# A change to a kernel

A Trainium2 kernel in raw Bass. Each change is traced through the code before it is run; then its result is given, and at the end why.

## The inputs

From the reference program:

~~~python
D_MODEL = 1024
BATCH = 1
SEQ = 256
DEPTH = 2
HEAD_DIM = 64
N_HEADS = D_MODEL // HEAD_DIM
N_HEADS_A = N_HEADS // 4
N_HEADS_B = N_HEADS // 4
N_HEADS_C = N_HEADS - N_HEADS_A - N_HEADS_B
WIDTH_A = N_HEADS_A * HEAD_DIM
WIDTH_B = N_HEADS_B * HEAD_DIM
WIDTH_C = N_HEADS_C * HEAD_DIM
DIFF_DIM = HEAD_DIM // 2
ROPE_THETA = 500000.0
ROPE_FRACTION = 4
Q_BLOCK = 128
MOBA_BLOCK = 256
MOBA_TOPK = 3
MOBA_Q_CHUNK = 32
DILATED_PATTERNS = ((128, 1), (512, 4), (2048, 16))
SW_BLOCK = 128
D_FF = ((8 * D_MODEL // 3 + 255) // 256) * 256
CONV_WIDTH = 3
EPS = 1e-6
NEG_INF = -1e30
DEPTH_2 = 1
SSM_WIDTH = D_MODEL // 2
SSM_GROUP = 16
SSM_GROUPS = SSM_WIDTH // SSM_GROUP
SSM_STATE = 64
DT_MIN = 1e-3
DT_MAX = 1e-1
ATTN_HEADS = 8
ATTN_KV_HEADS = 2
ATTN_WIDTH = ATTN_HEADS * HEAD_DIM
IDX_HEADS = 8
IDX_DIM = 32
TOPK_MAX = 256
ROPE_THETA_2 = 10000.0
NEG_BIG = -1e30
PEER_HEADS = 8
PEER_KEYS = 128
PEER_EXPERTS = PEER_KEYS * PEER_KEYS
PEER_KEY_DIM = 128
PEER_TOPK = 16
def setup_inputs(seed=0):
    out = dict(first_inputs(seed))
    for name, value in second_inputs(seed + 1).items():
        if name != "x":
            out[name + "_2"] = value
    return out
def setup_inputs(seed=0):
    import zlib
    import numpy as np
    out = dict(_drawn_inputs(seed))
    spreads = {}
    factors = {'a_re_2': 200.0,
     'norm_f_g_2': 22.961,
     'a_im_2': 32.4,
     'log_dt_2': 34.992,
     'b_re_2': 35.432,
     'b_im_2': 35.992,
     'c_re_2': 38.952,
     'c_im_2': 38.976}
    for name, (base, spread) in spreads.items():
        noise = np.random.default_rng([zlib.crc32(name.encode()), seed]).standard_normal(out[name].shape)
        drawn = base * np.exp(spread * noise) if base else spread * noise
        out[name] = __import__('jax').numpy.asarray(drawn.astype(out[name].dtype))
    for name, factor in factors.items():
        out[name] = (out[name] * factor).astype(out[name].dtype)
    return out
~~~

## The kernel

This version passes the check below. Parts that the changes do not touch are left out, as marked.

~~~python
import math
from contextlib import ExitStack
import numpy as np
import concourse.bass as bass
from concourse import mybir
F32 = mybir.dt.float32
F32R = mybir.dt.float32r
I32 = mybir.dt.int32
U32 = mybir.dt.uint32
BF16 = mybir.dt.bfloat16
ALU = mybir.AluOpType
ACTF = mybir.ActivationFunctionType
AX = mybir.AxisListType.X
EPS = 1e-6
NEG = -1e30
TAKEN = -3e38
# ... lines 17 to 25 left out
K_ID, K_IOTA, K_MC, K_MD, K_CA, K_SA, K_CI, K_SI, K_INV, K_T = 0, 128, 256, 768, 1280, 1344, 1408, 1440, 1472, 1484
# ... lines 27 to 38 left out
    def up(self, *events):
        self.n += self.step
        for ev in events:
            self.values[ev] = self.n
        return self.sem
# ... lines 44 to 46 left out
    def wait_ge(self, signal, *events):
        if not events:
            value = signal.n
        elif self.counting:
            value = 0
        else:
            value = max(signal.values[ev] for ev in events)
        if value > self.met.get(signal.name, 0):
            self.met[signal.name] = value
            self.e.wait_ge(signal.sem, value)
class Count:
    def then_inc(self, sem, n):
        return self
# ... lines 60 to 65 left out
def tcols(t):
    return slice(t * 128, (t + 1) * 128)
ALLC = slice(0, 256)
def program(nc, x_d, pos_d, consts_d, smalls_d, win_d, wout_d, wup_d, wdown_d, rows_d, wu_d, wqkv_d, wqk_d, wga_d, wsm_d,
            wglu_d, wsu_d, wau_d, wout2_d, wpq_d, keys_d, ut_d, vt_d, out_d, spill_d):
    with ExitStack() as ctx:
        def scoped(where, name, n, dt=F32):
            return where.enter_context(nc.sbuf_tensor(name, [128, n], dt))
# ... lines 74 to 83 left out
        tab_s = scoped(early, "tab", 8192)
# ... lines 85 to 100 left out
        gates = scoped(sc_2, "gates", 4096)[:, :].rearrange("p (t n) -> p t n", t=2)
        proj = scoped(sc_2, "proj", 2128)[:, :].rearrange("p (t n) -> p t n", t=2)
        uT = scoped(sc_2, "uT", 1024)[:, :].rearrange("p (i t) -> p i t", i=4)
        qT2 = scoped(sc_2, "qT2", 2304)[:, :].rearrange("p (k t) -> p k t", k=9)
        ssb = scoped(sc_2, "ssb", 2560)[:, :]
        BT = scoped(sc_2, "BT", 1024)[:, :].rearrange("p (j i s) -> p j i s", j=2, i=4)
        cw = scoped(sc_2, "cw", 1024)[:, :]
        gy = scoped(sc_2, "gy", 1024)[:, :].rearrange("p (i t) -> p i t", i=4)
        ssv = scoped(sc_2, "ssv", 1536)[:, :]
# ... lines 110 to 117 left out
        banks = [ctx.enter_context(nc.psum_tensor(f"bank{i}", [128, 512], F32)) for i in range(8)]
        def signal(name, step=1):
            return Signal(ctx.enter_context(nc.semaphore(name)), name, step)
        pe_out, act_out, dve_out, pool_out = [signal(n) for n in ("pe_out", "act_out", "dve_out", "pool_out")]
# ... lines 122 to 127 left out
        plan, first = [], {}
# ... lines 129 to 159 left out
        held, halves_of, before, halved = [], [], {}, {}
# ... lines 161 to 210 left out
        def unit_pair(i, k, kt, cols):
            return [w.rearrange("p (k c) -> p k c", k=kt)[:, k, cols] for w in (high_of(i), low_of(i))]
# ... lines 213 to 215 left out
        hTh = hh[:, :].rearrange("p (k t) -> p k t", k=8)
# ... lines 217 to 226 left out
        def con(c, n):
            return con_s[:, c - 128:c - 128 + n]
        def sml(c, n):
            return sml_s[:, c:c + n]
        def hT(k, cols):
            return hTh[:, k, cols], hTl[:, k, cols]
        iota = con(K_IOTA, 128)
        maskC = con(K_MC, 512).rearrange("p (t k) -> p t k", t=2)
# ... lines 235 to 254 left out
        m8 = stat(8)
# ... lines 256 to 272 left out
        for t in range(2):
            for h in range(4):
                o = 64 * (h % 2)
                maps1.append((t + 1, qkT[o:o + 64, 4 + h // 2, tcols(t)], qkT[o:o + 64, 6 + h // 2, 0:128 * t + 128],
                              [qkv[:, k, 1280 + 64 * h:1344 + 64 * h] for k in range(2)],
                              maskC[:, t, 0:128 * t + 128], 0.125, outs["B"][t], 256 * t + 64 * h, "B"))
        for t in range(2):
            for h in range(8):
                o = 64 * (h % 2)
                maps1.append((t + 1, qkT[o:o + 64, 8 + h // 2, tcols(t)], qkT[o:o + 64, 12 + h // 2, 0:128 * t + 128],
# ... lines 283 to 301 stand in the diff
        srcs2 = [proj[:, :, 128 * j:128 * j + 128] for j in range(4)]
        srcs2 += [kk_s.rearrange("p (t c) -> p t c", t=2)[:, :, 128 * j:128 * j + 128] for j in range(2)]
        srcs2 += [proj[:, :, 768 + 128 * j:896 + 128 * j] for j in range(2)]
        srcs2 += [ki_s.rearrange("p (t c) -> p t c", t=2)]
        maps2 = []
        for t in range(2):
# ... lines 308 to 321 left out
        S = RT(4096).rearrange("p (t n c) -> p t n c", t=2, n=16)
# ... lines 323 to 331 left out
        sel = RT(256).rearrange("p (a n) -> p a n", a=2)
# ... lines 333 to 344 left out
        bank_of = {}
        def ps(*item):
            return banks[bank_of[item]][:, :]
# ... lines 348 to 358 left out
        def sp(q):
            for i in range(n_units):
# ... lines 361 to 363 left out
                elif j is not None:
                    q.wait_ge(used_by(j), ("used", j))
                q.e.dma_start(raw_of(i), plan[i][0]).then_inc(slot_in[slot[i]].up(("raw", i)), 16)
            for t in range(2):
                q.wait_ge(dve_out, ("fin", t))
                q.e.dma_start(out_d[tcols(t), :], x[:, t, :]).then_inc(out_sent.up(("out", t)), 16)
            q.wait_ge(out_sent, ("out", 0), ("out", 1))
        def pe(p):
            emptied = [None] * 8
            turn = [0]
            def rot(of=range(8)):
                turn[0] += 1
                return list(of)[turn[0] % len(of)]
            def claim(b):
                if emptied[b]:
                    p.wait_ge(emptied[b][0], *emptied[b][1:])
            def mm(out, pairs):
                for i, (l, r) in enumerate(pairs):
                    m = p.e.matmul(out, l, r, start=i == 0, stop=i == len(pairs) - 1)
                return m
            def mm3(out, lhs, rhs, start, stop, ready=None):
                n = len(lhs)
                for i in range(n):
                    if ready:
                        ready(i)
                    for j, (a, b) in enumerate(((0, 0), (0, 1), (1, 0))):
                        m = p.e.matmul(out, lhs[i][a], rhs[i][b], start=start and i == 0 and j == 0, stop=stop and i == n - 1 and j == 2)
                return m
            def unit(i):
                if plan[i][2]:
                    p.wait_ge(lo_out(i), ("lo", i))
                else:
                    p.wait_ge(slot_in[slot[i]], ("raw", i))
# ... lines 397 to 407 left out
            def by_tokens(tag, u0, n_slabs, cw, nu, kper, off, ready, empties, of=range(8), skew=(), between=None):
# ... lines 409 to 432 left out
            def by_features(tag, u0, n_slabs, kt, c2, off, ready, empties):
                for n in range(n_slabs):
                    i = u0 + n
                    unit(i)
                    for c in range(c2):
                        b = rot()
                        claim(b)
                        m = mm3(banks[b][:, 0:256], [unit_pair(i, k, kt, tcols(c)) for k in range(kt)],
                                [hT(off + k, ALLC) for k in range(kt)], True, True, ready)
                        bank_of[tag, c2 * n + c] = b
                        emptied[b] = empties(c2 * n + c)
                        m.then_inc(pe_out.up(("mm", tag, c2 * n + c), ("used", i) if c == c2 - 1 else None), 1)
            def run(gen):
                for _ in gen:
                    pass
# ... lines 448 to 451 left out
            def scores(tag, maps, i, ready):
                nk, qT, kT = maps[i][0:3]
# ... lines 454 to 466 left out
            def weighted(tag, maps, buf, i):
                nk, v, ob, oc = maps[i][0], maps[i][3], maps[i][6], maps[i][7]
# ... lines 469 to 475 left out
            for L in range(DEPTH):
# ... lines 477 to 528 left out
                for f in range(NTILE):
                    b = rot()
                    claim(b)
                    for half in range(2):
# ... lines 533 to 536 left out
                        m.then_inc(pe_out.up(("used", i), ("up", L, f, half)), 1)
# ... lines 538 to 540 left out
                for f, t in down_order:
# ... lines 542 to 544 left out
                    for n in range(2):
# ... lines 546 to 548 left out
                        p.wait_ge(pool_out, ("y", L, f))
                        m = mm3(banks[b][:, :], [(yTh[:, f, tcols(t)], yTl[:, f, tcols(t)])], [unit_pair(i, 0, 1, slice(n * 512, (n + 1) * 512))],
                                f == 0, f == NTILE - 1)
                        if f == NTILE - 1:
                            bank_of["down", L, t, n] = b
                            emptied[b] = (dve_out, ("xd", L, t, n))
                            m.then_inc(pe_out.up(("down", L, t, n), ("used", i) if t and n else None), 1)
                        elif t and n:
                            m.then_inc(pe_out.up(("used", i)), 1)
# ... lines 558 to 561 left out
            for j in range(2):
                b = rot()
                claim(b)
                p.wait_ge(dve_out, "Br")
                for i in range(4):
                    m = p.e.transpose(banks[b][:, i * 128:(i + 1) * 128], Br[j][:, 4 * i:4 * i + 4, :].rearrange("p n c -> p (n c)"), ids[:, :])
# ... lines 568 to 577 stand in the diff
                b = 4 + n % 2
                claim(b)
                o = 32 * (n % 4)
                p.wait_ge(dve_out, ("BT", 0), ("ev", "u", 2))
                p.wait_ge(act_out, ("BT", 1), ("ev", "u", 3))
                for j in range(2):
                    m = mm(banks[b][:, 256 * j:256 * j + 256], [(BT[o:o + 32, j, n // 4, :], uT[o:o + 32, n // 4, :])])
                m.then_inc(pe_out.up(("bu", n)), 1)
                bank_of["bu", n] = b
                emptied[b] = (dve_out, ("prod", n))
            def state_out(n):
                yb = 6 + n // 4 % 2
                o = 32 * (n % 4)
# ... lines 591 to 616 stand in the diff
                        m = p.e.transpose(banks[b][:, s * 256 + t * 128:s * 256 + t * 128 + 128], srcs2[j + s][:, t, :], ids[:, :])
# ... lines 618 to 638 stand in the diff
                if c < 16:
                    scores("d", maps2, c, sel_ready)
                if 0 <= c - 2 < 16:
# ... lines 642 to 647 stand in the diff
            run(by_tokens("wau", first["wau"], 2, 512, 2, 2, 0, ready_tokens("ya"), lambda n, t: (dve_out, ("ga", n, t))))
            turned("me", gates, 8, (0, 1), lambda t: (dve_out, ("me", 1, 1)))
            run(by_tokens("wout2", first["wout2"], 2, 512, 4, 2, 0, ready_tokens("me"), lambda n, t: (dve_out, ("xa", 2, t, n)), skew=(0, 1)))
            turned(("f", 2), gates[:, :, 1024:2048], 8, (0, 1), lambda t: (dve_out, ("nrm", ("f", 2), t)))
            by_features("pq", first["wpq"], 16, 8, 1, 0, ready_both(("f", 2)), lambda c: (act_out if c % 2 else dve_out, ("ev", "pq", c)))
            u = first["keys"]
            for t in range(2):
                for n in range(0, 16, 4):
# ... lines 656 to 663 left out
                    m.then_inc(pe_out.up(("S", t, n), *([("used", u), ("used", u + 1)] if t and n == 12 else [])), 1)
                    bank_of["S", t, n] = b
                    emptied[b] = (act_out if n // 4 % 2 else dve_out, ("S", t, n))
            def hidden(j):
# ... lines 668 to 671 left out
                m.then_inc(pe_out.up(("used", i), ("hid", j)), 1)
                emptied[b] = (dve_out, ("HG", j)) if gated_before(j) else (act_out, ("H", j))
            def sel_turned(t):
# ... lines 675 to 679 left out
                m.then_inc(pe_out.up(("sel", t)), 1)
# ... lines 681 to 691 left out
            def down(js):
                for t in range(2):
                    for j in js:
# ... lines 695 to 698 left out
                        for n in range(2):
# ... lines 700 to 704 left out
                            if t and n:
                                m.then_inc(pe_out.up(("used", i), ("V", j), ("Vend", t) if j == 127 else None), 1)
# ... lines 707 to 717 left out
        def act(a):
# ... lines 719 to 722 left out
            def stream(i):
                while at[0] <= until[i]:
                    u = at[0]
                    at[0] += 1
                    if plan[u][2]:
                        a.wait_ge(slot_in[slot[u]], ("raw", u))
                        if halves_of[u] is not None:
                            a.wait_ge(pe_out, ("used", halves_of[u]))
                        a.e.activation(high_of(u), raw_of(u), ACTF.Copy).then_inc(act_hi.up(("hi", u)), 1)
            def do(out, src, f, ev, **kw):
                a.e.activation(out, src, f, **kw).then_inc(act_out.up(ev), 1)
# ... lines 734 to 755 left out
            def exps(tag, maps, buf, i):
                nk, scale = maps[i][0], maps[i][5]
# ... lines 758 to 762 left out
            def weights_copied(tag, maps, buf, i):
                nk = maps[i][0]
# ... lines 765 to 781 left out
            for L in range(DEPTH):
                for k in range(24):
                    if k == 0 and L:
                        turned(("n", 1), (1,), 2)
                    if k % 4 == 3:
                        a.wait_ge(pe_out, ("mm", ("win", L), k // 4, 1))
# ... lines 788 to 816 left out
                def y_high(f):
                    a.wait_ge(pool_out, ("ym", L, f))
                    do(yTh[:, f, :], cb[f % 4][0], ACTF.Copy, ("yh", L, f))
                for f in range(NTILE):
                    stream(first["wup", L] + 2 * f)
                    stream(first["wup", L] + 2 * f + 1)
                    if f >= 4:
                        a.wait_ge(pool_out, ("y", L, f - 4))
# ... lines 825 to 827 left out
                        do(cb[f % 4][half], ps("up", L, f)[:, 256 * half:256 * half + 256], ACTF.Identity, ("c", L, f, half), scale=col[:, 2:3], bias=col[:, 3:4])
# ... lines 829 to 848 left out
            a.wait_ge(pe_out, ("used", first["wdown", 1] + NTILE - 1))
            a.e.dma_start(ssb[:, 0:1024], wsm_d[:, 0:1024]).then_inc(wsb_in.up("wsb"), 16)
# ... lines 851 to 854 left out
            for c in range(4):
                if c % 2:
                    a.wait_ge(pe_out, ("mm", "u", c))
# ... lines 858 to 861 left out
            def projections():
                for n in range(2):
                    for h in range(4):
                        if h == 3:
                            for t in range(2):
                                a.wait_ge(pe_out, ("mm", "wqkv", n, t))
                                do(proj[:, t, n * 512:(n + 1) * 512], ps("wqkv", n, t), ACTF.Copy, ("ev", "wqkv", n, t))
                        stream(first["wqkv"] + 4 * n + h)
                        yield
                for t in range(2):
                    a.wait_ge(pe_out, ("mm", "wqk", 0, t))
                    do(proj[:, t, 1024:1064], ps("wqk", 0, t)[:, 0:40], ACTF.Copy, ("ev", "wqk", 0, t))
                stream(first["wqk"])
                yield
                for n in range(4):
                    for h in range(4):
                        if h == 3:
                            for t in range(2):
                                a.wait_ge(pe_out, ("mm", "wga", n, t))
# ... lines 881 to 923 stand in the diff
            turned("me", (0, 1), 2)
            for h in range(4):
                stream(first["wout2"] + h)
            stream_to_norm(("f", 2), first["wout2"] + 4, first["row", "f", 2], gates[:, :, 1024:2048], ("xa", 2))
            a.wait_ge(dve_out, ("nrm", ("f", 2), 1))
            a.e.dma_start(spill_d, xs[:, :]).then_inc(spilled.up("spill"), 16)
            for c in range(16):
                if c % 2:
                    a.wait_ge(pe_out, ("mm", "pq", c))
# ... lines 933 to 937 left out
                    do(S[:, t, n:n + 4, :], quad(ps("S", t, n)), ACTF.Copy, ("S", t, n))
# ... lines 939 to 978 left out
        def dve(v):
            at = [0]
            def stream(i):
                while at[0] <= until[i]:
                    u = at[0]
                    at[0] += 1
                    if plan[u][2] and lower[u] == "d":
                        v.wait_ge(act_hi, ("hi", u))
                        v.e.tensor_tensor(low_of(u), raw_of(u), high_of(u).bitcast(F32), ALU.subtract).then_inc(dve_lo.up(("lo", u)), 1)
            def tt(out, a, b, op, ev=None, alone=False):
                if not alone:
                    v.wait_ge(dve_out)
                v.e.tensor_tensor(out, a, b, op).then_inc(dve_out.up(ev), 1)
            def ts(out, a, s1, s2, op0, op1, ev=None):
                v.wait_ge(dve_out)
                if op1 is None:
                    v.e.tensor_scalar(out, a, s1, None, op0).then_inc(dve_out.up(ev), 1)
                else:
                    v.e.tensor_scalar(out, a, s1, s2, op0, op1).then_inc(dve_out.up(ev), 1)
            def stt(out, a, s, b, op0, op1, ev=None):
                v.wait_ge(dve_out)
                v.e.scalar_tensor_tensor(out, a, s, b, op0, op1).then_inc(dve_out.up(ev), 1)
            def copy(out, a, ev=None, alone=False):
                if not alone:
                    v.wait_ge(dve_out)
                v.e.tensor_copy(out, a).then_inc(dve_out.up(ev), 1)
# ... lines 1005 to 1007 left out
            def reduce_sum(out, a):
                v.wait_ge(dve_out)
                v.e.tensor_reduce(out, a, AX, ALU.add).then_inc(dve_out.up(), 1)
# ... lines 1011 to 1022 left out
            def halves_low(k0, n, cols, src, hi, ev):
                v.wait_ge(act_out, hi)
                tt(hTl[:, k0:k0 + n, cols], src, hTh[:, k0:k0 + n, cols].bitcast(F32), ALU.subtract, ev, alone=True)
# ... lines 1026 to 1120 left out
            def rope(u, half, cos, sin, tmp, ev):
                n = 2 * u.shape[2] * half
                per = tmp[0].shape[1] // n
                ts4 = [tmp[i // per][:, i % per * n:(i % per + 1) * n].rearrange("p (t u f) -> p t u f", t=2, u=u.shape[2]) for i in range(4)]
                x1, x2 = u[:, :, :, 0:half], u[:, :, :, half:2 * half]
                cb_ = cos.unsqueeze(2).broadcast_to([128, 2, u.shape[2], half])
                sb_ = sin.unsqueeze(2).broadcast_to([128, 2, u.shape[2], half])
                tt(ts4[0], x1, cb_, ALU.mult)
                tt(ts4[1], x2, sb_, ALU.mult, alone=True)
                tt(ts4[2], x2, cb_, ALU.mult, alone=True)
                tt(ts4[3], x1, sb_, ALU.mult, alone=True)
                tt(x1, ts4[0], ts4[1], ALU.subtract)
                tt(x2, ts4[2], ts4[3], ALU.add, ev)
            def masked(tag, maps, buf, i):
                nk, mask, scale, b = maps[i][0], maps[i][4], maps[i][5], i % 2
# ... lines 1136 to 1140 left out
            def weights_copied(tag, maps, buf, i):
                nk = maps[i][0]
# ... lines 1143 to 1176 left out
            for L in range(DEPTH):
# ... lines 1178 to 1224 left out
                for k in range(24):
                    if k == 0 and L:
                        v.wait_ge(pe_out, ("mm", ("win", L), 0, 0))
                        copy(qkv[:, 0, 0:512], ps(("win", L), 0, 0), ("ev", "win", L, 0, 0), alone=True)
                        turned(("n", 1), (1,), 2)
                    elif k == 0 or k % 4 == 3 and k > 3:
                        v.wait_ge(pe_out, ("mm", ("win", L), k // 4, 0))
# ... lines 1232 to 1254 left out
                        bank = ps("up", L, f)[:, 256 * half:256 * half + 256]
# ... lines 1256 to 1259 left out
                for f, t in down_order:
# ... lines 1261 to 1264 left out
                    if f == NTILE - 1:
# ... lines 1266 to 1268 left out
                        if L:
# ... lines 1270 to 1272 left out
                            v.e.tensor_tensor(mix[:, t, :], x[:, t, :], raw_of(row), ALU.mult
                                              ).then_inc(dve_out.up(("xg", t), ("used", row) if t else None), 1)
                            mean("g", t, False)
                            v.wait_ge(pool_out, ("rs", "g", t))
# ... lines 1277 to 1279 left out
                            v.wait_ge(pool_out, ("rs", ("n", 2), t))
# ... lines 1281 to 1283 left out
                            v.e.scalar_tensor_tensor(hn2[:, t, :], mix[:, t, :], sqg[:, t:t + 1], raw_of(row2), ALU.mult, ALU.mult
                                                     ).then_inc(dve_out.up(("nrm", ("n", 2), t), ("used", row2) if t else None), 1)
# ... lines 1286 to 1295 left out
            krb = kr.unsqueeze(2).broadcast_to([128, 16, 32])
            kib = ki.unsqueeze(2).broadcast_to([128, 16, 32])
            v.wait_ge(wsb_in, "wsb")
            tt(Br[0], Bb[0], krb, ALU.mult)
            tt(tmpb, Bb[1], kib, ALU.mult)
            tt(Br[0], Br[0], tmpb, ALU.subtract)
            tt(Br[1], Bb[1], krb, ALU.mult)
# ... lines 1303 to 1308 stand in the diff
                    v.wait_ge(pe_out, ("mm", "u", c))
                    copy(uT[:, c, :], ps("u", c)[:, 0:256], ("ev", "u", c), alone=True)
                stream(first["wu"] + c)
            v.wait_ge(pe_out, ("BT", 0))
            copy(BT[:, 0], quad(ps("BT", 0)), ("BT", 0), alone=True)
            fill = [first["wqkv"]]
            def projections(n):
                for _ in range(n):
                    stream(fill[0])
                    fill[0] += 1
            def skipped(n):
# ... lines 1320 to 1407 stand in the diff
                    v.wait_ge(act_out, ("ex", "d", 8 * t + 7))
                    reciprocal(r, den[:, 8 * t:8 * t + 8])
                    v.wait_ge(pe_out, ("pv", "d", 8 * t + 7))
# ... lines 1411 to 1417 stand in the diff
                if c % 2 == 0:
                    v.wait_ge(pe_out, ("mm", "pq", c))
                    copy(pqT[:, c, :], ps("pq", c)[:, 0:256], ("ev", "pq", c), alone=True)
                stream(first["wpq"] + c)
            for t in range(2):
                for n in (0, 8):
                    v.wait_ge(pe_out, ("S", t, n))
                    copy(S[:, t, n:n + 4, :], quad(ps("S", t, n)), ("S", t, n), alone=True)
            stream(first["keys"])
            stream(first["keys"] + 1)
            def top16(values, index, s_, ev=None):
                v.wait_ge(dve_out)
                v.e.max(values[:, 0:8], s_).then_inc(dve_out.up(), 1)
                v.wait_ge(dve_out)
                v.e.max_index(index[:, 0:8], values[:, 0:8], s_).then_inc(dve_out.up(), 1)
                v.wait_ge(dve_out)
                v.e.match_replace(s_, values[:, 0:8], s_, TAKEN).then_inc(dve_out.up(), 1)
                v.wait_ge(dve_out)
                v.e.max(values[:, 8:16], s_).then_inc(dve_out.up(), 1)
                v.wait_ge(dve_out)
                v.e.max_index(index[:, 8:16], values[:, 8:16], s_).then_inc(dve_out.up(), 1)
            def routing(t):
# ... lines 1440 to 1449 left out
                if t:
                    v.wait_ge(pe_out, ("sel", t - 1))
# ... lines 1452 to 1471 left out
            def sel_turned(t):
                bank = banks[2 + t]
                v.wait_ge(pe_out, ("sel", t))
# ... lines 1475 to 1538 left out
        def pool(g):
            at = [0]
            def stream(i):
                while at[0] <= until[i]:
                    u = at[0]
                    at[0] += 1
                    if plan[u][2] and lower[u] == "p":
                        g.wait_ge(act_hi, ("hi", u))
                        g.e.tensor_tensor(low_of(u), raw_of(u), high_of(u).bitcast(F32), ALU.subtract).then_inc(pool_lo.up(("lo", u)), 1)
            def tt(out, a, b, op, ev=None, alone=False):
                if not alone:
                    g.wait_ge(pool_out)
                g.e.tensor_tensor(out, a, b, op).then_inc(pool_out.up(ev), 1)
# ... lines 1552 to 1564 left out
            def rope(u, half, cos, sin, tmp, ev):
# ... lines 1566 to 1577 left out
            g.e.memset(neghalf, -0.5).then_inc(pool_out.up("neghalf"), 1)
# ... lines 1579 to 1581 left out
            for L in range(DEPTH):
# ... lines 1583 to 1588 left out
                for k in range(24):
                    stream(first["win", L] + k)
                    if k == 11:
                        g.wait_ge(dve_out, ("ev", "win", L, 2, 0), ("rope", L, 0))
# ... lines 1593 to 1628 left out
            fill = [first["wqkv"]]
            def projections(n):
                for _ in range(n):
                    stream(fill[0])
                    fill[0] += 1
            for n in range(16):
                cs = tab_s[:, :].rearrange("p (a n t) -> p a n t", a=2, n=16)[:, :, n, :]
# ... lines 1636 to 1651 stand in the diff
            for i in range(4):
                stream(first["wsu"] + i)
            for i in range(4):
                stream(first["wau"] + i)
            for h in range(4):
                stream(first["wout2"] + h)
# ... lines 1658 to 1676 left out
        def _(e):
            sp(Engine(e, False))
        @block.scalar
        def _(e):
            act(Engine(e, False))
        @block.vector
        def _(e):
            dve(Engine(e, False))
        @block.tensor
        def _(e):
            pe(Engine(e, False))
        @block.gpsimd
        def _(e):
# ... lines 1690 to 1709 left out
    for rot, o in ((8, 0), (16, 4)):
# ... lines 1711 to 1719 left out
def layout(i):
# ... lines 1721 to 1737 left out
    w_in = np.asarray(i["w_in"])
    a["win"] = np.stack([slabs(w_in[l], 512) for l in range(DEPTH)])
    a["wout"] = np.stack([slabs(np.asarray(i["w_out"])[l], 512) for l in range(DEPTH)])
    up = np.asarray(i["w_up"]).reshape(DEPTH, 8, 128, 2, NTILE, 128)
# ... lines 1742 to 1789 left out
~~~

## The check

Each version is built for the chip and then run in the instruction-level simulator with its race detector on. The run must end, and the outputs must be finite and agree with the reference within bounds. A version can fail by a data race, a semaphore race, a deadlock, NaN or inf, wrong values, a read of memory that it has not written, or a refusal by the build. The simulator fills memory that was never written with NaN and refuses most reads of bytes that still belong to an earlier tile. The race detector takes semaphore waits and drains, with what follows from them, as order. Queue order serves between TensorE's matmuls and transposes, except in the row-tile case below; on another engine it does not order a compute instruction's write after an earlier compute instruction's read, whatever the distance. It also counts as data races, when nothing orders them, two engines on one PSUM bank and 32-partition quadrant, reads included; two matmuls from different row tiles of one tiling mode into one bank and quadrant; and two Pool instructions in which different Q7 cores both read or both write the same 16 partitions, the cores being counted from each operand's start partition. A wait on an engine's compute instruction covers its earlier compute instructions. Most reads of SBUF or PSUM bytes last written under another tensor's name are refused, padding included.

## Change 1, to the kernel above

~~~diff
--- before.py
+++ after.py
@@ -283,19 +283,29 @@
                               [qkv[:, k, 2560 + 64 * h:2624 + 64 * h] for k in range(2)],
                               maskD[:, t, 0:128 * t + 128], 0.125, outs["C"][t], 64 * h, "C"))
         att2 = tab_s[:, 0:3072]
-        kk_s, ki_s = tab_s[:, 3072:3584], tab_s[:, 3584:3840]
-        rel = [tab_s[:, 4992 + 256 * j:5248 + 256 * j] for j in range(4)]
-        sc = [tab_s[:, 6016 + 256 * t:6272 + 256 * t] for t in range(2)]
-        mask2 = [tab_s[:, 6528 + 256 * t:6784 + 256 * t] for t in range(2)]
-        ya = tab_s[:, 7040:8064].rearrange("p (t n) -> p t n", t=2)
-        gt2 = ssb[:, 0:512]
+        kk_s, ki_s = tab_s[:, 4096:4608], tab_s[:, 4608:4864]
+        rel = [tab_s[:, 4864:5888].rearrange("p (h s) -> p h s", h=8), tab_s[:, 0:2048].rearrange("p (h s) -> p h s", h=8)]
+        sc = [tab_s[:, 5888 + 256 * t:6144 + 256 * t] for t in range(2)]
+        mask2 = [tab_s[:, 6400 + 256 * t:6656 + 256 * t] for t in range(2)]
+        ya = tab_s[:, 3072:4096].rearrange("p (t n) -> p t n", t=2)
+        ropeQ_tmp = [gates[:, 0, 1024:1664], gates[:, 1, 1024:1664], tab_s[:, 0:640], tab_s[:, 4096:4736]]
+        ropeI_tmp = [gates[:, 0, 1664:1952], gates[:, 1, 1664:1952], tab_s[:, 640:928], tab_s[:, 4736:5024]]
+        FILL = [2, 2, 2, 2, 2, 2, 1, 2, 1, 1, 2, 1, 1, 2, 1, 1]
+        assert sum(FILL) == 25
+        N_ROPE, N_REL = 5, 8
+        Q_TURNS = {7: (8, 6), 8: (0, 2), 9: (4, )}
+        CHOICE = {9: 3, 10: 3, 11: 3, 12: 3, 13: 3, 14: 4, 15: 4}
+        idx_of = [(t, h) for t in range(2) for h in range(4)]
+        IDX = {9: (0, 1, 2, 3), 10: (4, 5), 11: (6, 7)}
+        C_GLU, C_WSU = (4, 5), (9, 11, 13, 15)
+        gt2 = ssb[:, 0:1024].rearrange("p (c t) -> p c t", c=4)
         Bb = [ssb[:, 512 * j:512 * j + 512].rearrange("p (n c) -> p n c", n=16) for j in range(2)]
         Br = [ssb[:, 1024 + 512 * j:1536 + 512 * j].rearrange("p (n c) -> p n c", n=16) for j in range(2)]
         tmpb = ssb[:, 2048:2560].rearrange("p (n c) -> p n c", n=16)
         Cr, nCi = cw[:, 0:512], cw[:, 512:1024]
-        prod = [ssb[:, 1024 * j:1024 * j + 1024].rearrange("p (a b t) -> p a b t", a=2, b=2) for j in range(2)]
-        w_in, z, *states = [a.rearrange("p (a t) -> p a t", a=2) for a in
-                            [ssb[:, 2048:2560]] + [ssv[:, 512 * j:512 * j + 512] for j in range(3)]]
+        nCr = gy[:, 2:4, :].rearrange("p i t -> p (i t)")
+        prod, *turned_z = [a.rearrange("p (a b t) -> p a b t", a=2, b=2) for a in (ssb[:, 0:1024], ssb[:, 1024:2048], ssv[:, 512:1536])]
+        w_in, z = [a.rearrange("p (a t) -> p a t", a=2) for a in (ssb[:, 2048:2560], ssv[:, 0:512])]
         dsk = sml(S_DSK, 4)
         kk2 = kk_s.rearrange("p (t h r d) -> p t h r d", t=2, h=2, r=2)
         ki4 = ki_s.rearrange("p (t r d) -> p t r d", t=2, r=4)
@@ -568,10 +578,11 @@
                 m.then_inc(pe_out.up(("BT", j)), 1)
                 bank_of["BT", j] = b
                 emptied[b] = (act_out if j else dve_out, ("BT", j))
-            low, high = (0, 1, 2, 3), (4, 5, 6, 7)
+            low, side = [0, 1, 2, 3], (2, 3)
             def projections():
                 yield from by_tokens("wqkv", first["wqkv"], 2, 512, 4, 2, 0, ready_tokens(("n", 2)), lambda n, t: (act_out, ("ev", "wqkv", n, t)), of=low)
                 yield from by_tokens("wqk", first["wqk"], 1, 40, 1, 8, 0, ready_tokens(("n", 2)), lambda n, t: (act_out, ("ev", "wqk", n, t)), of=low)
+                low[:] = [0, 1]
                 yield from by_tokens("wga", first["wga"], 4, 512, 4, 2, 0, ready_tokens(("n", 2)), lambda n, t: (act_out, ("ev", "wga", n, t)), of=low)
             fill = projections()
             def state_in(n):
@@ -591,26 +602,19 @@
                 if n % 4 == 0:
                     claim(yb)
                 p.wait_ge(dve_out, "nCi")
-                p.wait_ge(pool_out, ("state", n))
-                for j, l in enumerate((Cr, nCi)):
-                    m = p.e.matmul(banks[yb][o:o + 32, 0:256], l[:, 32 * n:32 * n + 32], states[n % 2][:, j, :], start=j == 0, stop=j == 1, tile_position=(0, o))
+                p.wait_ge(pool_out, ("prod", n))
+                tz = turned_z[n % 2]
+                for j, (l, s) in enumerate(((Cr, tz[:, 0, 0, :]), (nCr, tz[:, 1, 1, :]), (nCi, tz[:, 0, 1, :]), (nCi, tz[:, 1, 0, :]))):
+                    m = p.e.matmul(banks[yb][o:o + 32, 0:256], l[:, 32 * n:32 * n + 32], s, start=j == 0, stop=j == 3, tile_position=(0, o))
                 m.then_inc(pe_out.up(("ys", n)), 1)
                 bank_of["ys", n // 4] = yb
                 emptied[yb] = (dve_out, ("gy", n // 4))
-            state_in(0)
-            for n in range(16):
-                if n + 1 < 16:
-                    state_in(n + 1)
-                if n:
-                    state_out(n - 1)
-                next(fill)
-            state_out(15)
-            for _ in range(4):
-                next(fill)
-            for j in (8, 6, 0, 2, 4):
-                b = rot(high)
+            def queries_turned(j):
+                b = rot(side)
                 claim(b)
-                p.wait_ge(dve_out, "dup")
+                p.wait_ge(act_out, "dup")
+                p.wait_ge(dve_out, "ropeQ")
+                p.wait_ge(pool_out, "ropeI")
                 ns = min(2, 9 - j)
                 for s in range(ns):
                     for t in range(2):
@@ -618,21 +622,41 @@
                 m.then_inc(pe_out.up(("qT2", j)), 1)
                 bank_of["qT2", j] = b
                 emptied[b] = (act_out, ("qT2", j))
-            def chosen(t):
-                for h in range(8):
-                    b = rot(high)
-                    claim(b)
-                    o = 32 * (h % 4)
-                    p.wait_ge(act_out, ("qT2", 6))
-                    mm(banks[b][:, 0:128 * t + 128], [(qT2[o:o + 32, 6 + h // 4, tcols(t)], qT2[o:o + 32, 8, 0:128 * t + 128])]
-                       ).then_inc(pe_out.up(("idx", t, h)), 1)
-                    bank_of["idx", t, h] = b
-                    emptied[b] = (act_out, ("rel", t, h))
-            chosen(0)
+            def index_scores(i):
+                t, h = idx_of[i]
+                nk, o = 128 * t + 128, 32 * h
+                b = rot(side)
+                claim(b)
+                p.wait_ge(act_out, ("qT2", 6), ("qT2", 8))
+                for s in range(2):
+                    m = mm(banks[b][:, nk * s:nk * s + nk], [(qT2[o:o + 32, 6 + s, tcols(t)], qT2[o:o + 32, 8, 0:nk])])
+                m.then_inc(pe_out.up(("idx", i)), 1)
+                bank_of["idx", i] = b
+                emptied[b] = (act_out, ("rel", i))
+            state_in(0)
+            for n in range(16):
+                if n + 1 < 16:
+                    state_in(n + 1)
+                if n:
+                    state_out(n - 1)
+                for j in Q_TURNS.get(n, ()):
+                    queries_turned(j)
+                for i in IDX.get(n, ()):
+                    index_scores(i)
+                for _ in range(FILL[n]):
+                    next(fill)
             run(fill)
-            by_features("glu", first["wglu"], 2, 4, 2, 0, lambda k: p.wait_ge(dve_out, ("gyl", k)), lambda c: (dve_out, ("glu", c)))
-            chosen(1)
-            run(by_tokens("wsu", first["wsu"], 2, 512, 2, 2, 4, lambda t, k: p.wait_ge(dve_out, ("ysl", k)), lambda n, t: (dve_out, ("gs", n, t))))
+            state_out(15)
+            def glu(n):
+                i, b = first["wglu"] + n, 6 + n
+                unit(i)
+                claim(b)
+                for c in range(2):
+                    m = mm3(banks[b][:, 256 * c:256 * c + 256], [unit_pair(i, k, 4, tcols(c)) for k in range(4)],
+                            [hT(k, ALLC) for k in range(4)], True, True, lambda k: p.wait_ge(dve_out, "gyl"))
+                m.then_inc(pe_out.up(("used", i), ("glu", n)), 1)
+                emptied[b] = (dve_out, ("glu", n))
+            up = by_tokens("wsu", first["wsu"], 2, 512, 2, 2, 4, lambda t, k: p.wait_ge(dve_out, ("ysl", k // 2)), lambda n, t: (dve_out, ("gs", n, t)), of=(6, 7))
             def sel_ready(i):
                 p.wait_ge(act_out, ("qT2", 4))
             for c in range(20):
@@ -642,6 +666,11 @@
                     weights_turned("d", maps2, att2, c - 2)
                 if 0 <= c - 4 < 16:
                     weighted("d", maps2, att2, c - 4)
+                if c in C_GLU:
+                    glu(C_GLU.index(c))
+                if c in C_WSU:
+                    next(up)
+            run(up)
             for t in range(2):
                 emptied[4 + t] = (dve_out, ("ya", t))
             turned("ya", ya, 4, (0, 1), lambda t: (dve_out, ("ya", t)))
@@ -881,43 +910,52 @@
                                 do(gates[:, t, n * 512:(n + 1) * 512], ps("wga", n, t), ACTF.Sigmoid, ("ev", "wga", n, t))
                         stream(first["wga"] + 4 * n + h)
                         yield
-            fill = projections()
-            for n in range(16):
-                next(fill)
-            a.wait_ge(dve_out, ("gy", 3))
-            do(gy, gy, ACTF.Gelu_apprx_tanh, "gelu")
-            for _ in range(4):
-                next(fill)
-            for j in (8, 6, 0, 2, 4):
+            def queries_turned(j):
                 ns = min(2, 9 - j)
                 a.wait_ge(pe_out, ("qT2", j))
                 do(qT2[:, j:j + ns, :], ps("qT2", j)[:, 0:256 * ns].rearrange("p (s t) -> p s t", s=ns), ACTF.Copy, ("qT2", j))
-            def chosen(t):
-                for h in range(8):
-                    a.wait_ge(pe_out, ("idx", t, h))
-                    if 8 * t + h >= 4:
-                        a.wait_ge(dve_out, ("rel", *divmod(8 * t + h - 4, 8)))
-                    do(rel[h % 4][:, 0:128 * t + 128], ps("idx", t, h)[:, 0:128 * t + 128], ACTF.Relu, ("rel", t, h))
-            chosen(0)
+            def index_scores(i):
+                t, h = idx_of[i]
+                a.wait_ge(pe_out, ("idx", i))
+                a.wait_ge(pool_out, ("prod", N_REL))
+                do(rel[t][:, h:8:4, :], ps("idx", i)[:, 0:256 * t + 256].rearrange("p (s k) -> p s k", s=2), ACTF.Relu, ("rel", i))
+            fill = projections()
+            for n in range(16):
+                if n == N_ROPE + 1:
+                    a.wait_ge(dve_out, "ropeQ")
+                    a.wait_ge(pool_out, "ropeI")
+                    for t in range(2):
+                        do(ki4[:, t], proj[:, t, 1024:1056].unsqueeze(1).broadcast_to([128, 4, 32]), ACTF.Copy, None)
+                    for t in range(2):
+                        kv = proj[:, t, 512:640].rearrange("p (h d) -> p h d", h=2)
+                        for r in range(2):
+                            do(kk2[:, t, :, r, :], kv, ACTF.Copy, "dup")
+                for j in Q_TURNS.get(n, ()):
+                    queries_turned(j)
+                for i in IDX.get(n, ()):
+                    index_scores(i)
+                for _ in range(FILL[n]):
+                    next(fill)
             for _ in fill:
                 pass
-            for i in range(4):
-                do(hTh[:, i, :], gy[:, i, :], ACTF.Copy, ("gyh", i))
-            for n in range(2):
-                for c in (2 * n, 2 * n + 1):
-                    a.wait_ge(pe_out, ("mm", "glu", c))
-                    do(ps("glu", c)[:, 0:256], ps("glu", c)[:, 0:256], ACTF.Sigmoid, ("glu", c))
-                    a.wait_ge(dve_out, ("glu", c))
-                    do(hTh[:, 4 + c, :], gt2[:, 256 * (c % 2):256 * (c % 2) + 256], ACTF.Copy, ("ysh", c))
-                stream(first["wglu"] + n)
-            chosen(1)
-            for i in range(4):
-                stream(first["wsu"] + i)
+            a.wait_ge(dve_out, ("gy", 3))
+            do(gy, gy, ACTF.Gelu_apprx_tanh, "gelu")
+            do(hTh[:, 0:4, :], gy, ACTF.Copy, "gyh")
             for c in range(18):
                 if c < 16:
                     exps("d", maps2, att2, c)
                 if 0 <= c - 2 < 16:
                     weights_copied("d", maps2, att2, c - 2)
+                if c == C_GLU[1] + 1:
+                    for n in range(2):
+                        a.wait_ge(pe_out, ("glu", n))
+                        do(banks[6 + n][:, :], banks[6 + n][:, :], ACTF.Sigmoid, ("glu", n))
+                        stream(first["wglu"] + n)
+                    for n in range(2):
+                        a.wait_ge(dve_out, ("glu", n))
+                        do(hTh[:, 4 + 2 * n:6 + 2 * n, :], gt2[:, 2 * n:2 * n + 2, :], ACTF.Copy, ("ysh", n))
+                if c - 1 in C_WSU:
+                    stream(first["wsu"] + C_WSU.index(c - 1))
             turned("ya", (0, 1), 1)
             for i in range(4):
                 stream(first["wau"] + i)
@@ -1303,6 +1341,7 @@
             tt(tmpb, Bb[0], kib, ALU.mult)
             tt(Br[1], Br[1], tmpb, ALU.add, "Br")
             v.wait_ge(wsc_in, "wsc")
+            ts(nCr, Cr, -1.0, None, ALU.mult, None)
             ts(nCi, nCi, -1.0, None, ALU.mult, None, "nCi")
             for c in range(4):
                 if c % 2 == 0:
@@ -1320,88 +1359,89 @@
                 i = n // 4
                 v.wait_ge(pe_out, ("ys", n))
                 stt(gy[:, i, :], uT[:, i, :], dsk[:, i:i + 1], ps("ys", i)[:, 0:256], ALU.mult, ALU.add, ("gy", i))
+            def chosen():
+                for t in range(2):
+                    s_, m_ = sc[t][:, 0:128 * t + 128], mask2[t][:, 0:128 * t + 128]
+                    for h in range(8):
+                        r, wcol = rel[t][:, h, :], proj[:, t, 1056 + h:1057 + h]
+                        v.wait_ge(act_out, ("rel", 4 * t + h % 4))
+                        if h == 0:
+                            ts(s_, r, wcol, None, ALU.mult, None)
+                        else:
+                            stt(s_, r, wcol, s_, ALU.mult, ALU.add)
+                        if h % 2:
+                            yield
+                    stt(s_, s_, 0.0625, maskC[:, t, 0:128 * t + 128], ALU.mult, ALU.add)
+                    for r in range(8):
+                        v.wait_ge(dve_out)
+                        v.e.max(m8, s_).then_inc(dve_out.up(), 1)
+                        v.wait_ge(dve_out)
+                        v.e.match_replace(s_, m8, s_, TAKEN).then_inc(dve_out.up(), 1)
+                        yield
+                    ts(m_, s_, -2e38, NEG, ALU.is_gt, ALU.mult)
+                    tt(m_, m_, maskC[:, t, 0:128 * t + 128], ALU.add, ("sel", t))
+            choice = chosen()
             for n in range(16):
                 cs = tab_s[:, :].rearrange("p (a n t) -> p a n t", a=2, n=16)[:, :, n, :]
                 csb = cs.unsqueeze(1).broadcast_to([128, 2, 2, 256])
                 bv = ps("bu", n)[:, :].rearrange("p (a t) -> p a t", a=2)
                 v.wait_ge(pe_out, ("bu", n))
                 v.wait_ge(act_out, ("tab", 1), ("BT", 1))
-                tt(prod[0], bv.unsqueeze(2).broadcast_to([128, 2, 2, 256]), csb, ALU.mult, ("prod", n))
+                tt(prod, bv.unsqueeze(2).broadcast_to([128, 2, 2, 256]), csb, ALU.mult, ("prod", n))
                 v.wait_ge(dve_out)
-                tt(w_in[:, 0, :], prod[0][:, 0, 0, :], prod[0][:, 1, 1, :], ALU.add, ("w", n, 0), alone=True)
-                tt(w_in[:, 1, :], prod[0][:, 1, 0, :], prod[0][:, 0, 1, :], ALU.subtract, ("w", n, 1), alone=True)
+                tt(w_in[:, 0, :], prod[:, 0, 0, :], prod[:, 1, 1, :], ALU.add, ("w", n, 0), alone=True)
+                tt(w_in[:, 1, :], prod[:, 1, 0, :], prod[:, 0, 1, :], ALU.subtract, ("w", n, 1), alone=True)
                 if n:
                     v.wait_ge(pool_out, ("prod", n - 1))
                 for j in range(2):
                     v.wait_ge(dve_out, ("w", n, j))
                     v.e.tensor_tensor_scan(z[:, j, :], rr[:, n:n + 1].broadcast_to([128, 256]), w_in[:, j, :], 0.0, ALU.mult, ALU.add
                                            ).then_inc(dve_out.up(("z", n)), 1)
-                if n % 4 == 0 and n:
-                    skipped(n - 1)
-                projections(1)
+                if n % 4 == 1 and n > 1:
+                    skipped(n - 2)
+                if n == N_ROPE:
+                    cosA = con(K_CA, 64).rearrange("p (t f) -> p t f", t=2)
+                    sinA = con(K_SA, 64).rearrange("p (t f) -> p t f", t=2)
+                    v.wait_ge(act_out, ("ev", "wqkv", 1, 1))
+                    rope(proj[:, :, 0:640].rearrange("p t (u d) -> p t u d", d=64), 32, cosA, sinA, ropeQ_tmp, "ropeQ")
+                for _ in range(CHOICE.get(n, 0)):
+                    next(choice)
+                projections(FILL[n])
             skipped(15)
-            cosA = con(K_CA, 64).rearrange("p (t f) -> p t f", t=2)
-            sinA = con(K_SA, 64).rearrange("p (t f) -> p t f", t=2)
-            v.wait_ge(pool_out, ("state", 15))
-            v.wait_ge(act_out, ("ev", "wqk", 0, 1))
-            rope(proj[:, :, 0:640].rearrange("p t (u d) -> p t u d", d=64), 32, cosA, sinA, [tab_s[:, 0:2560]], "ropeQ")
-            v.wait_ge(pool_out, "ropeI")
-            for t in range(2):
-                copy(ki4[:, t], proj[:, t, 1024:1056].unsqueeze(1).broadcast_to([128, 4, 32]))
-            for t in range(2):
-                kv = proj[:, t, 512:640].rearrange("p (h d) -> p h d", h=2)
-                for r in range(2):
-                    copy(kk2[:, t, :, r, :], kv, "dup")
-            projections(4)
-            def chosen(t):
-                s_, m_ = sc[t][:, 0:128 * t + 128], mask2[t][:, 0:128 * t + 128]
-                for h in range(8):
-                    r = rel[h % 4][:, 0:128 * t + 128]
-                    wcol = proj[:, t, 1056 + h:1057 + h]
-                    v.wait_ge(act_out, ("rel", t, h))
-                    if h == 0:
-                        ts(s_, r, wcol, None, ALU.mult, None, ("rel", t, h))
-                    else:
-                        stt(s_, r, wcol, s_, ALU.mult, ALU.add, ("rel", t, h))
-                stt(s_, s_, 0.0625, maskC[:, t, 0:128 * t + 128], ALU.mult, ALU.add)
-                for r in range(8):
-                    v.wait_ge(dve_out)
-                    v.e.max(m8, s_).then_inc(dve_out.up(), 1)
-                    v.wait_ge(dve_out)
-                    v.e.match_replace(s_, m8, s_, TAKEN).then_inc(dve_out.up(), 1)
-                ts(m_, s_, -2e38, NEG, ALU.is_gt, ALU.mult)
-                tt(m_, m_, maskC[:, t, 0:128 * t + 128], ALU.add, ("sel", t))
-            chosen(0)
+            def gated_slab(tag, which, n):
+                for t in range(2):
+                    sl = gates[:, t, which * 1024 + n * 512:which * 1024 + (n + 1) * 512]
+                    v.wait_ge(pe_out, ("mm", tag, n, t))
+                    tt(sl, ps(tag, n, t)[:, :], sl, ALU.mult, ("ga" if which else "gs", n, t))
+                    if which:
+                        s0 = gates[:, t, n * 512:(n + 1) * 512]
+                        tt(s0, s0, sl, ALU.add, ("me", n, t))
             projections(first["wglu"] - fill[0])
             v.wait_ge(act_out, "gelu")
-            for i in range(4):
-                halves_low(i, 1, ALLC, gy[:, i:i + 1, :], ("gyh", i), ("gyl", i))
-            for n in range(2):
-                for c in (2 * n, 2 * n + 1):
-                    tmp = gt2[:, 256 * (c % 2):256 * (c % 2) + 256]
-                    v.wait_ge(act_out, ("glu", c))
-                    tt(tmp, gy[:, c, :], ps("glu", c)[:, 0:256], ALU.mult, ("glu", c))
-                    halves_low(4 + c, 1, ALLC, tmp.unsqueeze(1), ("ysh", c), ("ysl", c))
-                stream(first["wglu"] + n)
-            chosen(1)
-            def gated(tag, which):
-                for n in range(2):
-                    for h in range(2):
-                        if h == 1:
-                            for t in range(2):
-                                sl = gates[:, t, which * 1024 + n * 512:which * 1024 + (n + 1) * 512]
-                                v.wait_ge(pe_out, ("mm", tag, n, t))
-                                tt(sl, ps(tag, n, t)[:, :], sl, ALU.mult, ("ga" if which else "gs", n, t))
-                                if which:
-                                    s0 = gates[:, t, n * 512:(n + 1) * 512]
-                                    tt(s0, s0, sl, ALU.add, ("me", n, t))
-                        stream(first[tag] + 2 * n + h)
-            gated("wsu", 0)
             for c in range(20):
+                if c == 8:
+                    for _ in choice:
+                        pass
                 if c < 16:
                     masked("d", maps2, att2, c)
                 if 0 <= c - 2 < 16:
                     weights_copied("d", maps2, att2, c - 2)
+                if c == 1:
+                    halves_low(0, 4, ALLC, gy, "gyh", "gyl")
+                if c < 8:
+                    next(choice, None)
+                if c == C_GLU[1] + 1:
+                    for n in range(2):
+                        v.wait_ge(act_out, ("glu", n))
+                        tt(gt2[:, 2 * n:2 * n + 2, :], gy[:, 2 * n:2 * n + 2, :], banks[6 + n][:, :].rearrange("p (c t) -> p c t", c=2), ALU.mult, ("glu", n))
+                        stream(first["wglu"] + n)
+                if c == C_GLU[1] + 2:
+                    for n in range(2):
+                        halves_low(4 + 2 * n, 2, ALLC, gt2[:, 2 * n:2 * n + 2, :], ("ysh", n), ("ysl", n))
+                if c in (C_WSU[1] + 2, C_WSU[3] + 2):
+                    gated_slab("wsu", 0, (c - C_WSU[1]) // 4)
+                if c - 1 in C_WSU:
+                    stream(first["wsu"] + C_WSU.index(c - 1))
                 if c - 4 in (7, 15):
                     t = (c - 4) // 8
                     r = rden[:, 8 * t:8 * t + 8]
@@ -1411,7 +1451,10 @@
                     tt(ya[:, t, :].rearrange("p (h d) -> p h d", h=8), banks[4 + t][:, :].rearrange("p (h d) -> p h d", h=8),
                        r.unsqueeze(2).broadcast_to([128, 8, 64]), ALU.mult, ("ya", t))
             turned("ya", (0, 1), 1)
-            gated("wau", 1)
+            for n in range(2):
+                stream(first["wau"] + 2 * n)
+                gated_slab("wau", 1, n)
+                stream(first["wau"] + 2 * n + 1)
             turned("me", (0, 1), 2)
             to_norm(("f", 2), "wout2", first["wout2"], first["row", "f", 2], gates[:, :, 1024:2048], ("xa", 2))
             for c in range(16):
@@ -1636,16 +1679,15 @@
                 csb = cs.unsqueeze(1).broadcast_to([128, 2, 2, 256])
                 g.wait_ge(dve_out, ("z", n))
                 g.wait_ge(act_out, ("tab", 1), ("BT", 1))
-                tt(prod[1], z.unsqueeze(2).broadcast_to([128, 2, 2, 256]), csb, ALU.mult, ("prod", n))
                 if n >= 2:
                     g.wait_ge(pe_out, ("ys", n - 2))
-                tt(states[n % 2][:, 0, :], prod[1][:, 0, 0, :], prod[1][:, 1, 1, :], ALU.subtract)
-                tt(states[n % 2][:, 1, :], prod[1][:, 0, 1, :], prod[1][:, 1, 0, :], ALU.add, ("state", n), alone=True)
-                projections(1)
-            cosI = con(K_CI, 32).rearrange("p (t f) -> p t f", t=2)
-            sinI = con(K_SI, 32).rearrange("p (t f) -> p t f", t=2)
-            g.wait_ge(act_out, ("ev", "wqk", 0, 1))
-            rope(proj[:, :, 768:1056].rearrange("p t (u d) -> p t u d", d=32), 16, cosI, sinI, [tab_s[:, 3840:4992]], "ropeI")
+                tt(turned_z[n % 2], z.unsqueeze(2).broadcast_to([128, 2, 2, 256]), csb, ALU.mult, ("prod", n))
+                if n == N_ROPE:
+                    cosI = con(K_CI, 32).rearrange("p (t f) -> p t f", t=2)
+                    sinI = con(K_SI, 32).rearrange("p (t f) -> p t f", t=2)
+                    g.wait_ge(act_out, ("ev", "wqk", 0, 1))
+                    rope(proj[:, :, 768:1056].rearrange("p t (u d) -> p t u d", d=32), 16, cosI, sinI, ropeI_tmp, "ropeI")
+                projections(FILL[n])
             projections(first["wglu"] - fill[0])
             for i in range(2):
                 stream(first["wglu"] + i)
~~~

### Trace

1. The hunks in diff order.
 - Buffers: `tab_s` is recut (`kk_s`, `ki_s`, `rel`, `sc`, `mask2`, `ya`, rope temporaries). `gt2` grows to 1024 columns. `nCr` is laid over `gy[:, 2:4, :]`. `prod` becomes one buffer, `turned_z` two, and `states` goes.
 - PE: `low` shrinks to banks 0, 1 at wga and `side` is banks 2, 3. `state_out` uses four matmuls. Query transposes and index scores move into the 16-step loop. glu goes to banks 6, 7, with wsu interleaved into the `c` loop.
 - ScalarE: the duplicates move here from VectorE, `rel` is written in pairs, and gelu plus one `gyh` copy come after the fill.
 - VectorE: `nCr`, a `chosen` generator, rope at step 5, glu and wsu gating inside the `c` loop.
 - Pool: only `turned_z` is made, and rope runs at step 5.

2. Does the table survive its early reuse? Step n reads columns 256n and 4096+256n, 256 each. The rope temporaries `tab_s[:, 0:928]` and `4096:5024` lie in steps 0 to 3. VectorE at n=5 has passed `v.wait_ge(pool_out, ("prod", n - 1))`, so prod 4 is complete, and Pool at n=5 has waited for z 5. The two sets are disjoint (0:640 against 640:928; 4096:4736 against 4736:5024). Shapes: 2·10·32 = 640 and 2·9·16 = 288, one temporary per product.

3. Could the rope temporaries in `gates` meet wga data? They use columns 1024 to 1951, which wga slabs 2 and 3 write. Slab 2's evacuation is fill item 20 (8+1+8+3). The cumulative FILL is 2, 4, 6, 8, 10, 12, 13, 15, 16, 17, 19, 20, 21, so item 20 falls at n=12. ScalarE waited for `"ropeQ"` and `"ropeI"` at n=6.

4. `kk_s` and `ki_s` are 4096:4864, the sine columns of steps 0 to 2. The same n=6 waits precede ScalarE's writes, and rope comes after prod 5 on each engine. PE then waits on `act_out, "dup"`, whose recorded value is that of the last copy.

5. `rel[0]` is 4864:5888 (steps 3 to 6) and `rel[1]` is 0:2048 (steps 0 to 7). ScalarE waits for `("prod", N_REL)`, which is 8, so both table readers are past. For i=0 the output is `rel[0][:, 0:8:4, :]`, shape [128, 2, 128], from 256 PSUM columns. For i=7 it is heads 3 and 7, [128, 2, 256], from 512 columns. PE's `6 + s` matches head h+4s.

6. Is `sc` or `mask2` written too early? `sc` covers steps 7 and 8; VectorE first writes it at n=9, after prod 8. The t=0 part has 4+8 = 12 yields; CHOICE gives 12 by n=12, so `mask2[0]` (step 9) is written at n=13. The total through n=15 is 23, the rest is taken in the `c` loop, and c=8 drains it before t=1 heads. No early write appears.

7. Is the algebra kept? Old: Cr(p00−p11) + nCi(p01+p10). New pairs: Cr·p00, nCr·p11, nCi·p01, nCi·p10. They agree. `turned_z[n % 2]` is rewritten only after `("ys", n - 2)`, and z only after Pool's prod n−1.

8. `nCr` shares bytes with `gy`. `gy[:, 2, :]` holds nCr for n=0 to 7 and is overwritten by `skipped(11)` at n=13, after the wait on `("ys", 11)`. `gy[:, 3, :]` holds n=8 to 15 and is overwritten after `("ys", 15)`. The event `"nCi"` is issued after nCr and `ts` waits for earlier VectorE work, so PE's wait covers both.

9. Can the loop lock up? At n=9, PE's `state_out(8)` needs `("gy", 1)`, which VectorE supplies by `skipped(7)` before its choice work. VectorE's choice needs rel 0 to 3, which ScalarE makes before its fill, from PE's index scores placed before PE's fill. At n=6 ScalarE needs the ropes of step 5, which precede the step-5 fills. Banks 2 and 3 are released by ScalarE in the order in which PE claims them. The unit look-ahead `until` and the banks of `scores` are left out, so glu at c=5 is not fully traceable.

10. The end of the ScalarE loop. The new lines stand next to each other:
 `a.wait_ge(dve_out, ("gy", 3))`
 `do(gy, gy, ACTF.Gelu_apprx_tanh, "gelu")`
 `do(hTh[:, 0:4, :], gy, ACTF.Copy, "gyh")`
 The second reads all 1024 columns of `gy` that the first is writing. Does `do` wait for its own engine? Its body is only `a.e.activation(out, src, f, **kw).then_inc(act_out.up(ev), 1)`, unlike VectorE's `copy`, which waits on `dve_out`. No wait stands between the two calls.

11. Did the old code have an order here? Between gelu and the `gyh` copies it had `a.wait_ge(pe_out, ("idx", t, h))`. PE issued those scores after `p.wait_ge(act_out, ("qT2", 6))`, an event later than gelu on ScalarE, so gelu was complete by transitivity. The diff moves that whole chain ahead of gelu, and the order went with it.

12. Does strict queue order supply it? The Trainium skill's ScalarE and VectorE queues are FIFO in issue, but its VectorE page says that the drain does not make a same-engine read after a write safe, and it names a ScalarE accumulator output used as the next op's `scale` as read stale. An adjacent write and read without a semaphore therefore has no order the detector can take. VectorE's `v.wait_ge(act_out, "gelu")` orders only VectorE.

13. Remaining places. `gt2` over 0:1024 follows the last `prod` through `tt`'s wait, and ScalarE reads it after `("glu", n)`. Sigmoid in banks 6, 7 waits for PE, and VectorE's read waits for ScalarE. hTh rows 0 to 3 are rewritten after `("gy", 3)`, which follows PE's whole fill by `("ys", 15)`. These are ordered.

14. Weighing. The buffer recutting, state algebra and step order hold as far as printed. The adjacent gelu write and copy read of `gy` on ScalarE is unordered on every schedule and is met before the attention loop. The forecast is a data race on `gy`; a deadlock from the hidden look-ahead is only possible.

Verdict before the run: it fails with a data race (chance of passing: 7 in 100).

### Result

The version failed with a data race.

~~~text
RaceCondition: Single-core race (core 0)
READ(gy) without proper synchronization with prior op WRITE(gy) which is Activation instruction #649, but this READ is only synchronized with Activation instructions through #645.
Prior Instruction I-2460 : ACT Activation wait:S[dve_out]>=785 out=[dt.float32@gy_set:[[1024, 128], [1, 1024]]] in=[dt.float32@gy_set:[[1024, 128], [1, 1024]], 0, 1, 0] func=ActivationFunctionType.Gelu_apprx_tanh  update:S[act_out]++1
Current Instruction I-2461 : ACT Activation out=[dt.float32r@hh_set:[[2048, 128], [1, 1024]]] in=[dt.float32@gy_set:[[1024, 128], [1, 1024]], 0, 1, 0] func=ActivationFunctionType.Copy  update:S[act_out]++1
~~~

## Trying a fix

Step 10 found it. The write of `gy` is I-2460, the gelu, Activation instruction #649; the read is I-2461, the `"gyh"` copy into `hTh`, ordered only through #645. It needs a ScalarE wait on gelu's completion between the two calls.

~~~diff
--- before.py
+++ after.py
@@ -941,4 +941,5 @@
             a.wait_ge(dve_out, ("gy", 3))
             do(gy, gy, ACTF.Gelu_apprx_tanh, "gelu")
+            a.wait_ge(act_out, "gelu")
             do(hTh[:, 0:4, :], gy, ACTF.Copy, "gyh")
             for c in range(18):
~~~

The wait asks for the count that gelu itself raises, so all of `gy` is written before the copy reads it. Gelu is already issued and depends on nothing later, so no cycle forms, and no count or buffer changes. What remains is a second fault behind this one: the left-out bank choice of `scores` against banks 6 and 7, or the look-ahead in `until`. The printed orders looked sound. Chance of passing: 82 in 100.

The patched version passed the check.

The run confirms that the wait on `"gelu"` closes the reported race and that no second fault hid behind it in the simulator; the patched version was not run on a chip. The patch cures the fault. It keeps every part of the change and gives up only an overlap of the gelu with the `"gyh"` copy. The forecast's doubt about `scores` and `until` rested on left-out lines; the pass shows no fault there.

## Why change 1 failed

By the check's statement, semaphore waits and drains, with what follows from them, make order, and queue order is said to serve between TensorE's matmuls and transposes, except in the row-tile case. The message shows that it did not cover this read of `gy` directly after the write on ScalarE. In the passing kernel `chosen(0)` stood between gelu and the copies. Its wait on PE's index scores led back to a ScalarE event later than gelu, and a wait on an engine's compute instruction covers its earlier compute instructions.

Harm on a chip is unclear. The Trainium skill's VectorE page reports stale same-engine reads, including a ScalarE accumulator output used as the next `scale`. This pair of a full-width output and the next activation's tensor input was not run on a chip.

The trace in hindsight. Steps 10 to 12 decided it, and they hold.

Step 9 is false in "needs `("gy", 1)`, which VectorE supplies by `skipped(7)`". `state_out(8)` claims bank 6 + 8 // 4 % 2 = 6, last released by `("gy", 0)`, from `skipped(3)` at n=5.

Step 6 is inexact in "c=8 drains it". The generator has 24 yields and 23 are taken through n=15; c=0 takes the 24th, and c=1 writes `mask2[1]` and ends it. The order that the step wants, the mask before the attention heads of t=1, holds, but the loop at c=8 finds nothing left.

Step 9 left glu at c=5 open because of hidden lines. The patched version, one wait longer, passes, which settles that doubt and the buffer reuse in steps 2 to 8 and 13 for the simulator only.

To carry over. When a change takes away the lines between two dependent instructions on one engine other than TensorE, check whether the removed lines between them carried the wait, perhaps through another engine, that proved the first complete.
